# A change to a kernel

A Trainium2 kernel in raw Bass. Each change is traced through the code before it is run; then its result is given, and at the end why.

## The inputs

From the reference program:

~~~python
D_MODEL = 1024
BATCH = 1
SEQ = 256
DEPTH = 1
GRID_W = 64
CTX_LEN = 256
N_BRANCH = 3
D_BR = D_MODEL // 2
HY_ORDER = 2
HY_BANDS = 16
HY_POS_DIM = 1 + 2 * HY_BANDS
HY_FILTER_HID = 64
HY_DECAY_SLOW = 3.07
HY_DECAY_FAST = 15.35
FN_GROUPS = 4
FN_GROUP_W = D_BR // FN_GROUPS
ML_HEADS = 4
ML_HD = D_BR // ML_HEADS
ML_CHUNK = 128
ML_FGATE_LO = 3.0
ML_FGATE_HI = 6.0
P_HY = 3 * D_BR
P_FN = D_BR
P_ML = 4 * D_BR
P_MLG = 4 * ML_HEADS
P_GATE = N_BRANCH * D_MODEL
OFF_FN = P_HY
OFF_ML = OFF_FN + P_FN
OFF_MLG = OFF_ML + P_ML
OFF_GATE = OFF_MLG + P_MLG
P_TOT = OFF_GATE + P_GATE
MOE_GROUPS = 4
MOE_PER_GROUP = 4
MOE_EXPERTS = MOE_GROUPS * MOE_PER_GROUP
MOE_TOPK = 2
EXPERT_HID = D_MODEL // 4
EPS = 1e-6
DEPTH_2 = 2
HEAD_DIM = 64
D_MIX = D_MODEL
A_HEADS = (3 * D_MIX) // (8 * HEAD_DIM)
A_WIDTH = A_HEADS * HEAD_DIM
IDX_HEADS = 4
IDX_DIM = HEAD_DIM
DSA_TOPK_MAX = 256
B_HEADS = D_MIX // (4 * HEAD_DIM)
B_QK_DIM = HEAD_DIM // 2
B_WIDTH = B_HEADS * HEAD_DIM
def setup_inputs(seed=0):
    out = dict(first_inputs(seed))
    for name, value in second_inputs(seed + 1).items():
        if name != "x":
            out[name + "_2"] = value
    return out
def setup_inputs(seed=0):
    import zlib
    import numpy as np
    out = dict(_drawn_inputs(seed))
    spreads = {}
    factors = {'norm1_w': 3.059,
     'norm2_w': 5.322,
     'hy_f_freq': 3.845,
     'ml_conv_b': 8.0,
     'ml_norm_w': 5.69,
     'moe_rg_b': 8.0,
     'moe_re_b': 8.0,
     'diff_lambda_2': 3.7,
     'diff_subln_2': 8.0,
     'g_attn_2': 6.464,
     'g_ffn_2': 5.451,
     'g_final_2': 5.578}
    for name, (base, spread) in spreads.items():
        noise = np.random.default_rng([zlib.crc32(name.encode()), seed]).standard_normal(out[name].shape)
        drawn = base * np.exp(spread * noise) if base else spread * noise
        out[name] = __import__('jax').numpy.asarray(drawn.astype(out[name].dtype))
    for name, factor in factors.items():
        out[name] = (out[name] * factor).astype(out[name].dtype)
    return out
~~~

## The kernel

This version passes the check below. Parts that the changes do not touch are left out, as marked.

~~~python
import math
from contextlib import ExitStack
import concourse.bass as bass
import numpy as np
from concourse import mybir
F32 = mybir.dt.float32
I32 = mybir.dt.int32
ALU = mybir.AluOpType
ACT = mybir.ActivationFunctionType
AX = mybir.AxisListType
P = 128
T = 256
NT = T // P
D = 1024
KD = D // P
DBR = D // 2
NBR = DBR // P
NH = 4
GW, GR = 64, T // 64
ML0 = 3 * DBR + DBR
MLG0 = ML0 + 4 * DBR
GATE0 = MLG0 + 16
E1, E1H = 16, D // 4
FF = 2816
CH = 256
NCH = FF // CH
E2 = 8
A_H, B_H, C_H, HD = 6, 4, 6, 64
O_QA, O_KA, O_VA, O_QI, O_KI, O_WI = 0, 384, 448, 512, 768, 832
O_QB, O_KB, O_VB, O_QC, O_KC, O_VC, D_IN = 836, 1092, 1348, 1604, 1988, 2372, 2756
TOPK = T // 4
EPS, SUB_EPS = 1e-6, 1e-5
MASKED = -1e30
TAKEN = -3e38
ROUND = 12582912.0
TWO_PI = (6.28125, 0.0019350051879882812, 3.019916150957033e-07)
PI = 3.1415925
NS = 3
SLOT = 6144
CONST = {}
# ... lines 41 to 46 left out
NCONST = _at
COLS = [("c", "c", 0, 8), ("c_ctx", "c_ctx", 0, 8), ("c_2", "c_2", 0, 8), ("n1", "norm1_w", 0, 8), ("n2", "norm2_w", 0, 8),
# ... lines 49 to 53 left out
COL = {}
_at = 0
for _n, _s, _r, _k in COLS:
    COL[_n] = _at
    _at += _k
NCOLB = -(-_at // P)
def shape_constants():
    blob = np.zeros((P, NCONST), np.float32)
    def put(name, a):
        o, w = CONST[name]
        blob[: a.shape[0], o:o + w] = a.reshape(a.shape[0], w)
    def rows(a):
        return a.reshape(NT, P, -1).transpose(1, 0, 2)
# ... lines 67 to 93 left out
    put("inv", np.tile(np.concatenate(inv).astype(np.float32), (P, 1)))
    return blob
G1 = E1 // 4
NA = 12
STAGES = ([("ada0", 4, 0)] + 4 * [("ada0", 1, 0), ("in1", 1, 0)]
# ... lines 99 to 102 left out
TURNS = {4: ((0, 1, 2, 1), (0, 2, 1)), NCH: (tuple(c % NS for c in range(NCH)), (2, 0, 1))}
# ... lines 104 to 128 left out
        for _ in range(count):
# ... lines 130 to 135 left out
PLAN = unit_plan()
START = {}
USED = {}
# ... lines 139 to 146 left out
ZQ, ZK, ZFN = 12, 16, 20
R_Z, R_KF, R_KC, R_V1, R_OG, R_VT, ARENA = 0, 6144, 10240, 11264, 13328, 14352, 15376
R_H3, R_SQ, R_PQ, R_DEC, R_W3, R_EXP, R_ROWS = 0, 4096, 8192, 8192, 10240, 12288, 14336
R_PJ, R_FM, R_SM, R_PT, R_IX, R_SEL = 0, 5512, 10376, 12424, 13448, 13960
R_SG, R_AT, R_YA, R_HE, R_SE, R_ST, R_YE, R_IOTA = 0, 512, 1024, 3072, 4096, 4352, 4608, 5632
FM_COLS = (0, 128, 256, 384, 320, 512, 640, 768, 704, 836, 964, 1092, 1220, 1604, 1732, 1860, 1988, 2116, 2244)
FM_QA, FM_KA, FM_QI, FM_KI, FM_QB, FM_KB, FM_QC, FM_KC = 0, (3, 4), 5, (7, 8), 9, 11, 13, 16
NFM = len(FM_COLS)
JOBS = [(br, h0, n, qb) for br, h0, n in (("B", 0, 4), ("B", 4, 4), ("C", 0, 4), ("C", 4, 2), ("A", 0, 4), ("A", 4, 2))
        for qb in range(NT)]
RMS = ("ctx", "x1", "x2", "final1", "a0", "f0", "a1", "f1", "final2")
TRS = ("ctx", "x1", "x2", "a0", "f0", "a1", "f1")
PAIRS, TILE = {4: (0, 2, 1, 3), 2: (0, 1)}, {4: 1, 2: 2}
LAM_INIT = [0.8 - 0.6 * math.exp(-0.3 * l) for l in range(2)]
def build(nc, A, blob_in, out):
    with ExitStack() as ctx:
        def sb(name, shape, dt=F32):
            return ctx.enter_context(nc.sbuf_tensor(name, shape, dt))
        sems = {}
        def sem(name):
            if name not in sems:
                sems[name] = ctx.enter_context(nc.semaphore(name))
            return sems[name]
        ring = sb("ring", [P, NS, SLOT])
        blob = sb("blob", [P, NCONST])
# ... lines 172 to 174 left out
        hT = sb("hT", [P, KD, T])
        late = sb("late", [P, 2 * D])
# ... lines 177 to 191 left out
        modc = sb("modc", [P, 16])
        ga = sb("ga", [P, 16])
        gac = sb("gac", [P, 8])
        kn = sb("kn", [P, 8])
        st = sb("st", [P, 16])
# ... lines 197 to 216 left out
        ps = ctx.enter_context(nc.psum_tensor("ps", [P, 8, 512], F32))
        def const(name, n=P):
            o, w = CONST[name]
            return blob[0:n, o:o + w]
        def const2(name):
            return const(name).rearrange("p (b n) -> p b n", b=NT)
        def region(off, *shape):
            n = int(np.prod(shape))
            v = arena[:, off:off + n]
            if len(shape) == 1:
                return v
            names = "abcd"[:len(shape)]
            return v.rearrange(f"p ({' '.join(names)}) -> p {' '.join(names)}", **dict(zip(names, shape)))
        def col(name, k, n=1):
            return colv[:, COL[name] + k:COL[name] + k + n]
        ident = const("ident")
        vrows = region(R_ROWS, NCOLB, P)
# ... lines 234 to 245 left out
        xn2 = xn[:, :].rearrange("p (b n) -> p b n", b=NT)
        hTc = late[:, :].rearrange("p (k n) -> p k n", k=KD)
        all_ps = ps[:, :, :].rearrange("p b n -> p (b n)")
# ... lines 249 to 252 left out
        block = ctx.enter_context(nc.Block())
        @block.sync
        def _(sp):
            def enter(entry):
                s, free, _ = entry
                if free:
                    sp.wait_ge(used, free)
                return s
            def columns(s, src, width):
                dst = ring[:, s, 0:KD * width].rearrange("p (k n) -> p k n", k=KD)
                for a, b in ((0, 3), (3, 6), (6, 8)):
                    sp.dma_start(dst[:, a:b, :], src[a * P:b * P, :].rearrange("(k p) n -> p k n", p=P)).then_inc(full[s], 16)
            def chunk(s, wg, wu, wd):
                for i, w in enumerate((wg, wu)):
                    sp.dma_start(ring[:, s, i * 2048:(i + 1) * 2048].rearrange("p (k n) -> p k n", k=KD),
                                 w.rearrange("(k p) n -> p k n", p=P)).then_inc(full[s], 16)
                sp.dma_start(ring[:, s, 4096:SLOT].rearrange("p (k n) -> p k n", k=2),
                             wd.rearrange("(k p) n -> p k n", p=P)).then_inc(full[s], 16)
# ... lines 271 to 290 left out
            def gate_and_branch(s, j):
                k, half = divmod(j, 2)
                src = A["w_in"][0, :, GATE0 + j * 512:GATE0 + (j + 1) * 512]
                dst = ring[:, s, 0:4096].rearrange("p (k n) -> p k n", k=KD)
                for a in (0, 4):
                    sp.dma_start(dst[:, a:a + 4, :],
                                 src[a * P:(a + 4) * P, :].rearrange("(k p) n -> p k n", p=P)).then_inc(full[s], 16)
                sp.dma_start(ring[:, s, 4096:SLOT].rearrange("p (k n) -> p k n", k=NBR),
                             A["w_branch"][0, k, :, half * 512:(half + 1) * 512].rearrange("(k p) n -> p k n", p=P)
                             ).then_inc(full[s], 16)
# ... lines 301 to 308 left out
            with sp.Fori(0, G1) as i:
                for c, (s, free, _) in enumerate(entries):
                    sp.wait_ge(used, i * body + free)
                    e = i * body + c
                    chunk(s, *(w[bass.ds(e, 1)].rearrange("a k n -> (a k) n") for w in (g1, u1, d1)))
# ... lines 314 to 319 left out
            with sp.Fori(0, E2) as e:
                for c, (s, free, _) in enumerate(entries):
                    sp.wait_ge(used, e * body + free)
                    h = slice(c * CH, (c + 1) * CH)
                    chunk(s, g2[bass.ds(e, 1), :, h].rearrange("a k n -> (a k) n"),
                          u2[bass.ds(e, 1), :, h].rearrange("a k n -> (a k) n"),
                          d2[bass.ds(e, 1), h, :].rearrange("a k n -> (a k) n"))
            sp.wait_ge(sem("y_final"), 1)
            sp.dma_start(out[0].rearrange("(b p) d -> p b d", p=P), xn2).then_inc(sem("stored"), 16)
            sp.wait_ge(sem("stored"), 16)
        @block.gpsimd
        def _(pool):
            pool.dma_start(blob[:, :], blob_in).then_inc(sem("consts_in"), 16)
            for name, src, r0, n in COLS:
                a = A[src]
                flat = a.rearrange(" ".join("abcd"[:a.ndim]) + " -> (" + " ".join("abcd"[:a.ndim]) + ")") if a.ndim > 1 else a
                v = flat[r0 * P:(r0 + n) * P].rearrange("(r p) -> r p", p=P)
                at, done = COL[name], 0
                while done < n:
                    b, p = divmod(at + done, P)
                    m = min(n - done, P - p)
                    pool.dma_start(vrows[p:p + m, b, :], v[done:done + m, :]).then_inc(sem("cols_in"), 16)
                    done += m
            pool.dma_start(fw1[:, :], A["hy_f_w1"][0]).then_inc(sem("filter_in"), 16)
            pool.dma_start(fw2[:, :], A["hy_f_w2"][0]).then_inc(sem("filter_in"), 16)
            pool.dma_start(region(R_W3, 2048)[0:64, :], A["hy_f_w3"][0]).then_inc(sem("filter_in"), 16)
            for i, name in enumerate(("hy_f_b1", "hy_f_b2", "hy_f_freq")):
                pool.dma_start(fcol[:, i:i + 1], A[name][0].rearrange("(p a) -> p a", a=1), allow_slow_non_contiguous=True).then_inc(sem("filter_in"), 16)
            pool.dma_start(region(R_DEC, 2048), A["hy_decay"][0].rearrange("o d c -> (o d c)").partition_broadcast(P)
                           ).then_inc(sem("decay_in"), 16)
            pool.dma_start(hT[:, :, :].rearrange("p k n -> p (k n)").rearrange("p (b d) -> p b d", b=NT),
                           A["ctx"][0].rearrange("(b p) d -> p b d", p=P)).then_inc(sem("ctx_in"), 16)
            pool.dma_start(x[:, :, :], A["x"][0].rearrange("(b p) d -> p b d", p=P)).then_inc(sem("x_in"), 16)
            pool.dma_start(rowv[:, :], A["b_in"][0, ML0 + 2 * DBR:MLG0].partition_broadcast(P)).then_inc(sem("rows_in"), 16)
            pool.dma_start(mlnw[:, :], A["ml_norm_w"][0].partition_broadcast(P)).then_inc(sem("rows_in"), 16)
            pool.dma_start(gb[:, :], A["b_in"][0, MLG0:GATE0].rearrange("(g h) -> h g", h=NH), allow_slow_non_contiguous=True).then_inc(sem("rows_in"), 16)
            pool.dma_start(wmlg[:, :, :], A["w_in"][0, :, MLG0:GATE0].rearrange("(k p) n -> p k n", p=P)).then_inc(sem("rows_in"), 16)
            pool.dma_start(rb1[:, 0:4], A["moe_rg_b"][0].partition_broadcast(P)).then_inc(sem("rows_in"), 16)
            pool.dma_start(rb1[:, 4:20], A["moe_re_b"][0].partition_broadcast(P)).then_inc(sem("rows_in"), 16)
            pool.dma_start(rw1[:, :, 0:4], A["moe_rg_w"][0].rearrange("(k p) n -> p k n", p=P)).then_inc(sem("rows_in"), 16)
            pool.dma_start(rw1[:, :, 4:20], A["moe_re_w"][0].rearrange("(k p) n -> p k n", p=P)).then_inc(sem("rows_in"), 16)
            pool.dma_start(rw2[:, :, :], A["w_router_2"][0].rearrange("(k p) n -> p k n", p=P)).then_inc(sem("rows_in"), 16)
            pool.dma_start(subln[:, :, :].rearrange("p a b -> p (a b)"),
                           A["diff_subln_2"].rearrange("a b -> (a b)").partition_broadcast(P)).then_inc(sem("rows_in"), 16)
            pool.dma_start(lamr[:, :, :, :].rearrange("p a b c -> p (a b c)"),
                           A["diff_lambda_2"].rearrange("a b c -> (a b c)").partition_broadcast(P)).then_inc(sem("rows_in"), 16)
            pool.dma_start(posi[:, :], A["positions_2"][0].rearrange("(b p) -> p b", p=P), allow_slow_non_contiguous=True).then_inc(sem("rows_in"), 16)
            pool.wait_ge(sem("ml_gates"), 1)
            pool.dma_start(late[:, 0:D], A["norm_f_w"].partition_broadcast(P)).then_inc(sem("late_in"), 16)
            pool.dma_start(late[:, D:2 * D], A["g_final_2"].partition_broadcast(P)).then_inc(sem("late_in"), 16)
        N_COLS_IN = sum(1 + (COL[n] // P != (COL[n] + k - 1) // P) for n, _, _, k in COLS)
        N_ROWS_IN = 12
        @block.tensor
        def _(pe):
            mm = nc.tensor.matmul
            def unit(entry):
                s, _, n = entry
                pe.wait_ge(full[s], DMA3 * n)
                return s
            def w512(s, k, a=0, n=512, width=512):
                return ring[:, s, k * width + a:k * width + a + n]
            def ada(a, u, bank):
                pe.wait_ge(sem("ada_sum"), NA * a + u + 1)
                s = PLAN[f"ada{a}"][0][u][0]
                for i in range(2 if a == 0 and u < 4 else 1):
                    for m in range(4):
                        o = 64 * i + 4 * u + m
                        last = mm(ps[:, bank, o:o + 1], ring[:, s, 4096 + i * 512 + m * P:4096 + i * 512 + (m + 1) * P],
                                  const("ones")[:, 0:1], start=True, stop=True)
                last.then_inc(used, 1)
            def gate_rows(a):
                pe.wait_ge(sem("diag"), a + 1)
                for g in range(16):
                    last = mm(ps[:, 4 + g // 4, (g % 4) * P:(g % 4 + 1) * P], const("ones"), xn[:, g * P:(g + 1) * P],
                              start=True, stop=True)
                last.then_inc(sem("gaterow_mm"), 1)
            pe.wait_ge(sem("consts_in"), 16)
            pe.wait_ge(sem("cols_in"), 16 * N_COLS_IN)
            total = sum(k for *_, k in COLS)
            for b in range(NCOLB):
                n = min(P, total - b * P)
                last = nc.tensor.transpose(ps[:, 0, b * P:b * P + n], vrows[0:n, b, :], ident[0:n, 0:n])
            last.then_inc(sem("cols_t"), 1)
            pe.wait_ge(sem("filter_in"), 96)
# ... lines 404 to 430 left out
            for o in range(2):
                for ri, table in enumerate(("cs", "ss")):
                    for m in range(NT):
                        for b in range(NT):
                            last = mm(ps[:, 4 * o + 2 * ri + m, :], const2(table)[:, b, m * P:(m + 1) * P], pq[:, b, o, ri, :],
                                      start=b == 0, stop=b == NT - 1)
            last.then_inc(sem("spectra_mm"), 1)
            pe.wait_ge(sem("spectra_in"), 1)
            def turn(name):
                i = TRS.index(name)
                for b in range(NT):
                    pe.wait_ge(sem("normed"), NT * i + b + 1)
                    for k in range(KD):
                        last = nc.tensor.transpose(ps[:, 4 + k // 2, (k % 2) * T + b * P:(k % 2) * T + (b + 1) * P],
                                                   xn2[:, b, k * P:(k + 1) * P], ident)
                last.then_inc(sem("turned"), 1)
            def columns_by(s, src, bank, second=None):
                for m in range(4):
                    if m == 2 and second:
                        pe.wait_ge(*second)
                    for k in range(KD):
                        last = mm(ps[:, bank + m // 2, (m % 2) * T:(m % 2 + 1) * T], w512(s, k, m * P, P), src[:, k, :],
                                  start=k == 0, stop=k == KD - 1)
                return last
            def rows_by(s, src, bank, n=512, second=None):
                for b in range(NT):
                    if b and second:
                        pe.wait_ge(*second)
                    for k in range(KD):
                        last = mm(ps[:, bank + b, 0:n], src[:, k, b * P:(b + 1) * P], w512(s, k, 0, n, n),
                                  start=k == 0, stop=k == KD - 1)
                return last
            turn("ctx")
            pe.wait_ge(sem("hT_ready"), 2)
            turn("x1")
            pe.wait_ge(sem("hT_ready"), 4)
            entries = PLAN["in1"][0]
            for g in range(4):
                ada(0, 4 + g, 2 * g + 1)
                s = unit(entries[g])
                columns_by(s, hT, 2 * g, (sem("mod_in"), 2 + g)).then_inc(used, 1)
            s = unit(entries[4])
            pe.wait_ge(sem("z_in"), 1)
            columns_by(s, hT, 0).then_inc(sem("k_mm"), 1)
            pe.wait_ge(sem("z_in"), 2)
            columns_by(s, hTc, 2).then_inc(used, 1)
            pe.wait_ge(sem("z_in"), 3)
            ada(0, 8, 5)
            s = unit(entries[5])
            columns_by(s, hT, 4, (sem("mod_in"), 6)).then_inc(used, 1)
            s = unit(entries[6])
            pe.wait_ge(sem("z_in"), 4)
            rows_by(s, hT, 6).then_inc(sem("vo_mm"), 1)
            pe.wait_ge(sem("z_in"), 5)
            rows_by(s, hTc, 0).then_inc(used, 1)
            pe.wait_ge(sem("z_in"), 6)
            ada(0, 9, 3)
            s = unit(entries[7])
            rows_by(s, hT, 2, second=(sem("mod_in"), 7)).then_inc(used, 1)
            pe.wait_ge(sem("rows_in"), 16 * N_ROWS_IN)
            pe.wait_ge(sem("z_in"), 7)
# ... lines 492 to 601 left out
            def out_proj(name, src):
                for half, entry in enumerate(PLAN[name][0]):
                    if name == "out1":
                        ada(1, 9 + half, 4 + half)
                    s = unit(entry)
                    rows_by(s, src, 2 * half).then_inc(used, 1)
# ... lines 608 to 638 left out
                def gather(j):
                    pe.wait_ge(ready, j + 1)
                    for k in range(KD):
                        for b in range(NT):
                            mm(ps[:, 4 + k // 4, (k % 4) * P:(k % 4 + 1) * P], xn2[:, b, k * P:(k + 1) * P], sel[:, b, :],
                               start=b == 0, stop=b == NT - 1)
                    for b in range(NT):
                        last = mm(ps[:, 6, 0:experts], sel[:, b, :], comb[:, b, bass.ds(j * experts, experts)],
                                  start=b == 0, stop=b == NT - 1)
                    last.then_inc(sem(f"{name}_gathered"), 1)
                def spread(j):
                    pe.wait_ge(y, j * experts + 1)
                    pe.wait_ge(selt_in, j + 1)
                    pe.wait_ge(sem(f"{name}_weights"), j + 1)
                    for b in range(NT):
                        for half in range(2):
                            last = mm(ps[:, 4 + 2 * b + half, :], selT[:, b * P:(b + 1) * P], ye[:, half * 512:(half + 1) * 512],
                                      start=True, stop=True)
                    last.then_inc(sem(f"{name}_spread"), 1)
# ... lines 658 to 682 left out
            def router(rw, n, i):
                for b in range(NT):
                    for k in range(KD):
                        last = mm(ps[:, 3, b * 32:b * 32 + n], hT[:, k, b * P:(b + 1) * P], rw[:, k, :],
                                  start=k == 0, stop=k == KD - 1)
                last.then_inc(sem("router_mm"), 1)
# ... lines 689 to 692 left out
            pe.wait_ge(sem("hT_ready"), 6)
# ... lines 694 to 696 left out
            for l in range(2):
                pe.wait_ge(sem("block_done"), l + 1)
                turn(f"a{l}")
                pe.wait_ge(sem("hT_ready"), 8 + 4 * l)
# ... lines 701 to 755 left out
                for j, (br, h0, n, qb) in enumerate(JOBS):
# ... lines 757 to 759 left out
                    heads = n // 2 if br == "B" else n
                    pe.wait_ge(sem("probs"), done + 1)
                    if j == 0:
                        pe.wait_ge(sem("ix_in"), 2 * (l + 1))
# ... lines 764 to 768 left out
                    last.then_inc(sem("pt_mm"), 1)
                    pe.wait_ge(sem("pt_in"), done + 1)
                    if j >= 2:
                        pe.wait_ge(sem("o_in"), done - 1)
                    for i in range(heads):
                        v_ = {"A": O_VA, "B": O_VB + (h0 // 2 + i) * HD, "C": O_VC + (h0 + PAIRS[n][i]) * HD}[br]
# ... lines 775 to 786 left out
                turn(f"f{l}")
                pe.wait_ge(sem("hT_ready"), 10 + 4 * l)
                if l == 0:
                    for c, entry in enumerate(PLAN["ff"][0]):
                        ada(2, c, 2)
                        s = unit(entry)
                        chunk_mm(s, hidden + 2 * c + 2, c == 0, c == NCH - 1, (sem("hT_ready"), 10))
# ... lines 794 to 797 left out
        @block.scalar
        def _(act):
            ac = nc.scalar.activation
            def sqrt_of(i, width, src, dst):
                act.wait_ge(sem("ms"), i)
                ac(dst, src, ACT.Sqrt).then_inc(sem("std"), 1)
            def turned(n, dst, gain, shift):
                act.wait_ge(sem("turned"), n)
                for k in range(KD // 2, KD):
                    last = ac(dst[:, k, :], ps[:, 4 + k // 2, (k % 2) * T:(k % 2 + 1) * T], ACT.Identity,
                              bias=shift[:, k:k + 1], scale=gain[:, k:k + 1])
                last.then_inc(sem("hT_ready"), 1)
            act.wait_ge(sem("cols"), 1)
            ac(cact[:, :], col("c", 0, 24), ACT.Silu).then_inc(sem("c_act"), 1)
            for i in range(2):
                act.wait_ge(sem("filter_a"), i + 1)
# ... lines 814 to 824 left out
            ac(sinn[:, :, :], ang[:, 2, :, :], ACT.Sin)
            ac(cosn[:, :, :], ang[:, 3, :, :], ACT.Sin).then_inc(sem("rope_in"), 1)
            act.wait_ge(sem("kn_in"), 1)
            ac(kn[:, :], kn[:, :], ACT.Sqrt).then_inc(sem("kn_sqrt"), 1)
            std = st[:, 2:4]
            sqrt_of(1, 2, st[:, 0:2], std)
            turned(1, hTc, gac, modc)
            sqrt_of(2, 2, st[:, 0:2], std)
            turned(2, hT, ga, mod)
            for g, (dst, b0, bank) in enumerate(((z[:, 0:4], 0, 0), (z[:, 4:8], 4, 2), (z[:, 8:12], 8, 4), (z[:, 12:16], 16, 6),
                                                 (z[:, 16:20], 20, 0), (kc, 20, 2), (z[:, 20:24], 12, 4))):
                if g == 4:
                    act.wait_ge(sem("k_mm"), 1)
# ... lines 838 to 844 left out
            act.wait_ge(sem("fnet_mm"), 1)
            ac(xn[:, :], all_ps[:, 0:2048], ACT.Copy).then_inc(sem("fnet_in"), 1)
            act.wait_ge(sem("fnet_mm"), 2)
            ac(z[:, ZFN:ZFN + 4, :], ps[:, 4:6, :].rearrange("p b (a n) -> p (b a) n", a=2), ACT.Copy).then_inc(sem("fnet_in"), 1)
            for o in range(2):
                act.wait_ge(sem("hy_t"), o + 1)
                ac(vt, ps[:, 0:2, :], ACT.Copy).then_inc(sem("hy_rows"), 1)
                if o == 0:
                    act.wait_ge(sem("conv_qk"), 1)
# ... lines 854 to 869 left out
            act.wait_ge(sem("ml_t"), 1)
            ac(z[:, ZQ:ZQ + 4, :], ps[:, 2:4, :].rearrange("p b (a n) -> p (b a) n", a=2), ACT.Copy).then_inc(sem("ml_yT"), 1)
            for j in range(6):
                k, half = divmod(j, 2)
# ... lines 874 to 880 left out
            def chunk_silu(n, cols=T):
                for hb in range(2):
                    act.wait_ge(sem("gu_mm"), n - 1 + hb)
                    act.wait_ge(sem("act_ready"), n - 1 + hb)
                    ac(region(R_SG, 2, T)[:, hb, 0:cols], ps[:, hb, 0:cols], ACT.Silu).then_inc(sem("gate_silu"), 1)
            def moe_silu(i, units, hidden):
                act.wait_ge(sem("flag"), i + 1)
                over = act.value_load(flags[P - 1:P, i:i + 1], min_val=0, max_val=1)
                with act.If(over > 0):
                    with act.Fori(0, units) as c:
                        chunk_silu(c * 2 + hidden + 2)
                with act.Else():
                    with act.Fori(0, units) as c:
                        chunk_silu(c * 2 + hidden + 2, P)
                act.drain()
# ... lines 896 to 904 left out
            for l in range(2):
                sqrt_of(6 + 3 * l, 2, st[:, 0:2], std)
                turned(4 + 2 * l, hT, ga, mod)
                for j, (c, w) in enumerate(IN2_COLS):
                    act.wait_ge(used, USED[f"in2_{l}"][j])
                    bank = 2 * (j % 4)
                    ac(region(R_PJ, NT, D_IN)[:, :, c:c + w], ps[:, bank:bank + 2, 0:w], ACT.Copy).then_inc(sem("pj_in"), 1)
                n_t = -(-NFM // 4)
                fm = region(R_FM, NFM, T)
                for q in range(n_t):
                    act.wait_ge(sem("fm_mm"), n_t * l + q + 1)
                    n = min(4, NFM - 4 * q)
                    src = ps[:, 2 * (q % 2):2 * (q % 2) + 2, :].rearrange("p b (a n) -> p (b a) n", a=2)
                    ac(fm[:, 4 * q:4 * q + n, :], src[:, 0:n, :], ACT.Copy).then_inc(sem("fm_in"), 1)
                for qb in range(NT):
                    act.wait_ge(sem("ix_mm"), NT * l + qb + 1)
# ... lines 921 to 927 left out
                def exps(j):
                    _, _, n, qb = JOBS[j]
                    ns = (qb + 1) * P
                    act.wait_ge(sem("row_max"), len(JOBS) * l + j + 1)
                    for i in range(n):
                        last = ac(sm[:, j % 2, i, 0:ns], sm[:, j % 2, i, 0:ns], ACT.Exp, bias=amx[:, j % 2, i:i + 1],
                                  accum_out=asum[:, j % 2, i:i + 1])
                    last.then_inc(sem("exped"), 1)
# ... lines 936 to 962 left out
        def _(dve):
            v = nc.vector
            fence = dve.drain
            def bc(ap, *shape):
                return ap.to_broadcast(list(shape))
            def reduce_angle(r, a, k):
                v.tensor_scalar(k, a, 1.0 / (2 * math.pi), ROUND, ALU.mult, ALU.add)
                fence()
                v.tensor_scalar(k, k, ROUND, None, ALU.subtract)
                fence()
                v.scalar_tensor_tensor(r, k, -TWO_PI[0], a, ALU.mult, ALU.add)
                fence()
                v.scalar_tensor_tensor(r, k, -TWO_PI[1], r, ALU.mult, ALU.add)
                fence()
                v.scalar_tensor_tensor(r, k, -TWO_PI[2], r, ALU.mult, ALU.add)
                fence()
                return v.tensor_scalar(r, r, PI, -PI, ALU.min, ALU.max)
            def ada_sum(a, u):
                s, _, n = PLAN[f"ada{a}"][0][u]
                dve.wait_ge(full[s], DMA3 * n)
                vectors = (0, 8) if a == 0 and u < 4 else (0,) if a == 0 else (16,)
                for k in range(KD):
                    if k:
                        fence()
                    for i, c in enumerate(vectors):
                        acc = ring[:, s, 4096 + i * 512:4096 + (i + 1) * 512]
                        w = ring[:, s, k * 512:(k + 1) * 512]
                        if k == 0:
                            last = v.tensor_scalar(acc, w, cact[:, c:c + 1], None, ALU.mult)
                        else:
                            last = v.scalar_tensor_tensor(acc, w, cact[:, c + k:c + k + 1], acc, ALU.mult, ALU.add)
                last.then_inc(sem("ada_sum"), 1)
            def mod_in(a, u0, u1, bank):
                dve.wait_ge(used, USED[f"ada{a}"][u1 - 1])
                if a == 0 and u0 == 0:
                    v.tensor_copy(modc[:, :], ps[:, bank, 64:80])
                v.tensor_copy(modn[:, 4 * u0:4 * u1], ps[:, bank, 4 * u0:4 * u1]).then_inc(sem("mod_in"), 1)
# ... lines 1000 to 1046 left out
            dve.wait_ge(sem("filter_ssum"), 1)
            v.tensor_scalar(kn[:, :], ps[:, 1, 0:8], EPS, None, ALU.add).then_inc(sem("kn_in"), 1)
            dve.wait_ge(sem("kn_sqrt"), 1)
            v.reciprocal(kn[:, :], kn[:, :])
            dve.wait_ge(sem("lam_exp"), 1)
            for l in range(2):
                v.tensor_scalar(lamt[:, 4 + l:5 + l], lamt[:, 2 * l:2 * l + 1], lamt[:, 2 * l + 1:2 * l + 2], LAM_INIT[l],
                                ALU.subtract, ALU.add)
            mod_in(0, 0, 4, 3)
            ada_sum(0, 4)
            dve.wait_ge(sem("spectra_mm"), 1)
            v.tensor_copy(region(R_KF, 4096), all_ps[:, :]).then_inc(sem("spectra_in"), 1)
            v.memset(v1[:, :, :, P:P + 1], 1.0)
            def ada_first(a, gain):
                fence()
                v.tensor_tensor(mod[:, 0:16], modn[:, 0:16], col(f"ab{a}", 0, 16), ALU.add)
                fence()
                v.scalar_tensor_tensor(ga[:, 0:8], mod[:, 8:16], 1.0, col(gain, 0, 8), ALU.add, ALU.mult)
                fence()
            def ada_rest(a, gain):
                fence()
                v.tensor_tensor(mod[:, 16:48], modn[:, 16:48], col(f"ab{a}", 16, 32), ALU.add)
                fence()
                v.scalar_tensor_tensor(ga[:, 8:16], mod[:, 32:40], 1.0, col(gain, 0, 8), ALU.add, ALU.mult)
                fence()
            def gate_rows(a):
                for g in range(16):
                    c = 16 + g if g < 8 else 32 + g
                    last = v.tensor_scalar(xn[:, g * P:(g + 1) * P], ident, mod[:, c:c + 1], None, ALU.mult)
                last.then_inc(sem("diag"), 1)
                dve.wait_ge(sem("gaterow_mm"), a + 1)
                v.tensor_copy(grow[:, :, :].rearrange("p a n -> p (a n)"), all_ps[:, 2048:4096]).then_inc(sem("gaterow_in"), 1)
                fence()
            def rstd(i, src):
                for b in range(NT):
                    v.tensor_tensor_reduce(xn2[:, b, :], src[:, b, :], src[:, b, :], 1.0, 0.0, ALU.mult, ALU.add, st[:, b:b + 1])
                fence()
                v.tensor_scalar(st[:, 0:2], st[:, 0:2], 1.0 / D, EPS, ALU.mult, ALU.add).then_inc(sem("ms"), 1)
                dve.wait_ge(sem("std"), i)
                v.reciprocal(st[:, 4:6], st[:, 2:4])
                fence()
            def norm(i, src, n, dst, gain, shift):
                rstd(i, src)
                for b in range(NT):
                    v.tensor_scalar(xn2[:, b, :], src[:, b, :], st[:, 4 + b:5 + b], None, ALU.mult).then_inc(sem("normed"), 1)
                dve.wait_ge(sem("turned"), n)
                for k in range(KD // 2):
                    last = v.tensor_scalar(dst[:, k, :], ps[:, 4 + k // 2, (k % 2) * T:(k % 2 + 1) * T],
                                           gain[:, k:k + 1], shift[:, k:k + 1], ALU.mult, ALU.add)
                last.then_inc(sem("hT_ready"), 1)
            ada_first(0, "n1")
            v.tensor_tensor(modc[:, :], modc[:, :], col("ab0", 0, 16), ALU.add)
            fence()
            v.scalar_tensor_tensor(gac[:, :], modc[:, 8:16], 1.0, col("n1", 0, 8), ALU.add, ALU.mult)
            fence()
            dve.wait_ge(sem("ctx_in"), 16)
            norm(1, hT[:, :, :].rearrange("p k n -> p (k n)").rearrange("p (b d) -> p b d", b=NT), 1, hTc, gac, modc)
            dve.wait_ge(sem("x_in"), 16)
            norm(2, x, 2, hT, ga, mod)
            def conv(blocks, j0, w, wcount, bias, acc):
                acc = acc.rearrange("p (a r c) -> p a r c", a=2, c=GW)
                grids = [z[:, bass.ds(b + j0, 1), :].rearrange("p a (r c) -> p (a r) c", c=GW) for b in blocks]
                def tap(b, t):
                    return colv[:, bass.ds(b + t * wcount + COL[w], 1)]
                for a, b in enumerate(blocks):
                    v.tensor_copy(acc[:, a], colv[:, bass.ds(b + COL[bias], 1)].unsqueeze(2).to_broadcast([P, GR, GW]))
                fence()
                for dr in (-1, 0, 1):
                    for dc in (-1, 0, 1):
                        if dr == dc == 0:
                            continue
                        ro, co = slice(max(0, -dr), GR - max(0, dr)), slice(max(0, -dc), GW - max(0, dc))
                        ri, ci = slice(max(0, dr), GR - max(0, -dr)), slice(max(0, dc), GW - max(0, -dc))
                        for a, b in enumerate(blocks):
                            v.scalar_tensor_tensor(acc[:, a, ro, co], grids[a][:, ri, ci], tap(b, (dr + 1) * 3 + dc + 1),
                                                     acc[:, a, ro, co], ALU.mult, ALU.add)
                        fence()
                for a, b in enumerate(blocks):
                    v.scalar_tensor_tensor(grids[a], grids[a], tap(b, 4), acc[:, a], ALU.mult, ALU.add)
                fence()
# ... lines 1127 to 1139 left out
            def v_in(sb0, bank):
                for b in range(NT):
                    last = v.tensor_tensor(v1[:, sb0 + b, :, 0:P], ps[:, bank + b, :].rearrange("p (h n) -> p h n", h=NH),
                                           rowv[:, 0:DBR].rearrange("p (h n) -> p h n", h=NH), ALU.add)
                last.then_inc(sem("vo_in"), 1)
# ... lines 1145 to 1222 left out
            def scans(dst, src, op, second):
                v.tensor_tensor_scan(dst[:, 0, :], src[:, 0, :], second(src[:, 0, :]), 0.0, op, op)
                v.tensor_tensor_scan(dst[:, 1, 0:T][:, ::-1], src[:, 1, 0:T][:, ::-1], second(src[:, 1, 0:T][:, ::-1]), 0.0, op, op)
                fence()
                v.tensor_tensor_scan(dst[:, 1, T:2 * T][:, ::-1], src[:, 1, T:2 * T][:, ::-1],
                                     second(src[:, 1, T:2 * T][:, ::-1]), dst[:, 1, 0:1], op, op)
                fence()
# ... lines 1230 to 1241 left out
            def weight_args(j):
                h, d = divmod(j, 2)
                w = xn[:, (j % 2) * 1024:(j % 2 + 1) * 1024].rearrange("p (s n) -> p s n", s=4)
                if j >= 2:
                    dve.wait_ge(sem("ml_pv"), j - 1)
                for s in range(4):
                    c = (d * 4 + s) * 4 + h
                    last = v.tensor_scalar(w[:, s, :], ps[:, 2 + 2 * d + h // 2, (h % 2) * T:(h % 2 + 1) * T], gcol[:, c:c + 1], 0.0,
                                           ALU.add, ALU.min)
                last.then_inc(sem("ml_w"), 1)
# ... lines 1252 to 1291 left out
            v.tensor_scalar(st[:, 0:8], st[:, 0:8], 1.0 / P, EPS, ALU.mult, ALU.add).then_inc(sem("ms"), 1)
            dve.wait_ge(sem("std"), 3)
# ... lines 1294 to 1317 left out
            def out_add(stage):
                for half in range(2):
                    h = slice(half * 512, (half + 1) * 512)
                    if stage == "out1":
                        mod_in(1, 9 + half, 10 + half, 4 + half)
                        ada_sum(1, 10 + half)
                    dve.wait_ge(used, USED[stage][half])
                    v.tensor_tensor(xn2[:, :, h], ps[:, 2 * half:2 * half + 2, :], bc(grow[:, 0, h].unsqueeze(1), P, NT, 512), ALU.mult)
                    fence()
                    v.tensor_tensor(x[:, :, h], x[:, :, h], xn2[:, :, h], ALU.add)
                fence()
            def first_of(dst, val, m, n, eq, cs):
                v.tensor_scalar(eq, val, m, None, ALU.is_equal)
                fence()
                v.tensor_tensor_scan(cs, eq, const("zero")[:, 0:n], 0.0, ALU.add, ALU.add)
                fence()
                v.scalar_tensor_tensor(dst, cs, 1.0, eq, ALU.is_equal, ALU.mult)
                fence()
            def top2(b, val, n):
                r = rt[:, b, :]
                v.tensor_reduce(r[:, 32:33], val, AX.X, ALU.max)
                fence()
                first_of(r[:, 48:48 + n], val, r[:, 32:33], n, r[:, 64:64 + n], r[:, 72:72 + n])
                v.scalar_tensor_tensor(r[:, 80:80 + n], r[:, 48:48 + n], TAKEN, val, ALU.mult, ALU.add)
                fence()
                v.tensor_reduce(r[:, 33:34], r[:, 80:80 + n], AX.X, ALU.max)
                fence()
                first_of(r[:, 56:56 + n], r[:, 80:80 + n], r[:, 33:34], n, r[:, 64:64 + n], r[:, 72:72 + n])
                v.tensor_tensor(r[:, 30:31], r[:, 33:34], r[:, 32:33], ALU.subtract).then_inc(sem("rt_max"), 1)
# ... lines 1347 to 1403 left out
            def chunk_act(n, cols=T):
                for hb in range(2):
                    dve.wait_ge(sem("gate_silu"), n - 1 + hb)
                    v.tensor_tensor(region(R_AT, 2, T)[:, hb, 0:cols], region(R_SG, 2, T)[:, hb, 0:cols],
                                    ps[:, hb, cols:2 * cols], ALU.mult).then_inc(sem("act_ready"), 1)
            def moe_act(name, i, jobs, experts, chunks, hidden):
# ... lines 1410 to 1421 left out
                def select(j):
                    for b in range(NT):
                        last = v.tensor_scalar(sel[:, b, :], iota, slots[:, b, bass.ds(j, 1)], None, ALU.is_equal)
                    last.then_inc(sem(f"{name}_sel"), 1)
                def he_in(j):
                    dve.wait_ge(sem(f"{name}_gathered"), j + 1)
                    for k in range(KD):
                        last = v.tensor_scalar(he[:, k, :], ps[:, 4 + k // 4, (k % 4) * P:(k % 4 + 1) * P],
                                               ga[:, 8 + k:9 + k], mod[:, 24 + k:25 + k], ALU.mult, ALU.add)
                    last.then_inc(sem(f"{name}_he"), 1)
                def weights_in():
                    v.tensor_copy(wslot[:, 0:experts], ps[:, 6, 0:experts]).then_inc(sem(f"{name}_weights"), 1)
                def add(j):
                    dve.wait_ge(sem(f"{name}_spread"), j + 1)
                    v.tensor_tensor(ya, ya, ps[:, 4:8, :].rearrange("p (b a) n -> p b (a n)", b=NT), ALU.add
                                    ).then_inc(sem(f"{name}_added"), 1)
                with dve.If(over > 0):
                    v.memset(ya, 0.0).then_inc(sem(f"{name}_y_read"), 1)
                    with dve.Fori(0, jobs) as j:
                        for c in range(body):
# ... lines 1442 to 1450 left out
                    fence()
                    ffn_add(ya).then_inc(sem("block_done"), 1)
                with dve.Else():
                    v.memset(ya, 0.0)
# ... lines 1455 to 1459 left out
                    with dve.Fori(0, jobs) as j:
                        for c in range(body):
# ... lines 1462 to 1464 left out
                            if c % chunks == chunks - 1:
                                x_ = c // chunks
                                fence()
                                if c == 0:
                                    dve.wait_ge(sem(f"{name}_spread"), j + 1)
                                dve.wait_ge(used, j * body + START[name] + c + 1)
                                if x_ == 0:
# ... lines 1472 to 1478 left out
                            elif c == 1:
                                dve.wait_ge(sem(f"{name}_placed"), j + 1)
                                v.tensor_copy(selT, ps[:, 7, 0:T]).then_inc(sem(f"{name}_selT"), 1)
                                select(j + 1)
                        fence()
                        weights_in()
                    add(jobs)
                    fence()
                    ffn_add(ya).then_inc(sem("block_done"), 1)
                fence()
            def ffn_add(src):
                v.tensor_tensor(xn2, src, bc(grow[:, 1, :].unsqueeze(1), P, NT, D), ALU.mult)
                fence()
                return v.tensor_tensor(x[:, :, :], x[:, :, :], xn2, ALU.add)
            out_add("out1")
# ... lines 1494 to 1503 left out
            for l in range(2):
# ... lines 1505 to 1626 left out
                fence()
                v.tensor_scalar(st[:, 0:8], st[:, 0:8], 1.0 / HD, SUB_EPS, ALU.mult, ALU.add).then_inc(sem("ms"), 1)
                dve.wait_ge(sem("std"), 7 + 3 * l)
                v.reciprocal(st[:, 8:16], st[:, 8:16])
                fence()
# ... lines 1632 to 1644 left out
                if l == 0:
# ... lines 1646 to 1649 left out
                    hidden += 2 * NCH
                    ffn_add(ps[:, 4:8, :].rearrange("p (b a) n -> p b (a n)", b=NT)).then_inc(sem("block_done"), 1)
                    fence()
            router2()
            moe_act("moe2", 1, E2, 1, NCH, hidden)
            rstd(12, x)
            dve.wait_ge(sem("late_in"), 32)
            for b in range(NT):
                last = v.scalar_tensor_tensor(xn2[:, b, :], x[:, b, :], st[:, 4 + b:5 + b], late[:, D:2 * D], ALU.mult, ALU.mult)
            last.then_inc(sem("y_final"), 1)
_INS = ["x", "c", "ctx", "c_ctx", "ada_w", "ada_b", "norm1_w", "norm2_w", "w_in", "b_in", "hy_conv_w", "hy_conv_b", "hy_f_w1",
        "hy_f_b1", "hy_f_w2", "hy_f_b2", "hy_f_w3", "hy_f_freq", "hy_decay", "hy_skip", "ml_conv_w", "ml_conv_b",
        "ml_norm_w", "w_branch", "w_out", "moe_rg_w", "moe_rg_b", "moe_re_w", "moe_re_b", "moe_w_gate", "moe_w_up",
        "moe_w_down", "norm_f_w", "c_2", "positions_2", "w_in_2", "w_out_2", "diff_lambda_2", "diff_subln_2",
        "w_ada_2", "b_ada_2", "g_attn_2", "g_ffn_2", "w_ff_gate_2", "w_ff_up_2", "w_ff_down_2", "w_router_2",
        "w_exp_gate_2", "w_exp_up_2", "w_exp_down_2", "g_final_2"]
def kernel(**inputs):
# ... lines 1667 to 1670 left out
    for name in _INS:
        a = np.ascontiguousarray(inputs[name])
        arrays[f"in_{name}"] = a
        aps[name] = nc.dram_tensor(f"in_{name}", a.shape, mybir.dt.from_np(a.dtype), kind="ExternalInput").ap()
    aps["b_in_gate"] = aps["b_in"][:, GATE0:GATE0 + 3 * D]
    arrays["in_tables"] = shape_constants()
    tables = nc.dram_tensor("in_tables", (P, NCONST), F32, kind="ExternalInput").ap()
    out = nc.dram_tensor("out_y", (1, T, D), F32, kind="ExternalOutput").ap()
# ... lines 1679 to 1682 left out
~~~

## The check

Each version is built for the chip and then run in the instruction-level simulator with its race detector on. The run must end, and the outputs must be finite and agree with the reference within bounds. A version can fail by a data race, a semaphore race, a deadlock, NaN or inf, wrong values, a read of memory that it has not written, or a refusal by the build. The simulator fills memory that was never written with NaN and refuses most reads of bytes that still belong to an earlier tile.

## Change 1, to the kernel above

~~~diff
--- before.py
+++ after.py
@@ -324,9 +324,10 @@
                     chunk(s, g2[bass.ds(e, 1), :, h].rearrange("a k n -> (a k) n"),
                           u2[bass.ds(e, 1), :, h].rearrange("a k n -> (a k) n"),
                           d2[bass.ds(e, 1), h, :].rearrange("a k n -> (a k) n"))
-            sp.wait_ge(sem("y_final"), 1)
-            sp.dma_start(out[0].rearrange("(b p) d -> p b d", p=P), xn2).then_inc(sem("stored"), 16)
-            sp.wait_ge(sem("stored"), 16)
+            for b in range(NT):
+                sp.wait_ge(sem("y_final"), b + 1)
+                sp.dma_start(out[0, b * P:(b + 1) * P, :], xn2[:, b, :]).then_inc(sem("stored"), 16)
+            sp.wait_ge(sem("stored"), 16 * NT)
         @block.gpsimd
         def _(pool):
             pool.dma_start(blob[:, :], blob_in).then_inc(sem("consts_in"), 16)
@@ -435,7 +436,7 @@
                             last = mm(ps[:, 4 * o + 2 * ri + m, :], const2(table)[:, b, m * P:(m + 1) * P], pq[:, b, o, ri, :],
                                       start=b == 0, stop=b == NT - 1)
             last.then_inc(sem("spectra_mm"), 1)
-            pe.wait_ge(sem("spectra_in"), 1)
+            pe.wait_ge(sem("spectra_in"), 2)
             def turn(name):
                 i = TRS.index(name)
                 for b in range(NT):
@@ -828,6 +829,8 @@
             ac(kn[:, :], kn[:, :], ACT.Sqrt).then_inc(sem("kn_sqrt"), 1)
             std = st[:, 2:4]
             sqrt_of(1, 2, st[:, 0:2], std)
+            act.wait_ge(sem("spectra_mm"), 1)
+            ac(region(R_KF + 2048, 2048), all_ps[:, 2048:4096], ACT.Copy).then_inc(sem("spectra_in"), 1)
             turned(1, hTc, gac, modc)
             sqrt_of(2, 2, st[:, 0:2], std)
             turned(2, hT, ga, mod)
@@ -1054,8 +1057,31 @@
                                 ALU.subtract, ALU.add)
             mod_in(0, 0, 4, 3)
             ada_sum(0, 4)
+            def rstd(i, src):
+                for b in range(NT):
+                    v.tensor_tensor_reduce(xn2[:, b, :], src[:, b, :], src[:, b, :], 1.0, 0.0, ALU.mult, ALU.add, st[:, b:b + 1])
+                fence()
+                v.tensor_scalar(st[:, 0:2], st[:, 0:2], 1.0 / D, EPS, ALU.mult, ALU.add).then_inc(sem("ms"), 1)
+                dve.wait_ge(sem("std"), i)
+                v.reciprocal(st[:, 4:6], st[:, 2:4])
+                fence()
+            def norm_rows(i, src):
+                rstd(i, src)
+                for b in range(NT):
+                    v.tensor_scalar(xn2[:, b, :], src[:, b, :], st[:, 4 + b:5 + b], None, ALU.mult).then_inc(sem("normed"), 1)
+            def norm(i, src, n, dst, gain, shift):
+                norm_rows(i, src)
+                norm_columns(n, dst, gain, shift)
+            def norm_columns(n, dst, gain, shift):
+                dve.wait_ge(sem("turned"), n)
+                for k in range(KD // 2):
+                    last = v.tensor_scalar(dst[:, k, :], ps[:, 4 + k // 2, (k % 2) * T:(k % 2 + 1) * T],
+                                           gain[:, k:k + 1], shift[:, k:k + 1], ALU.mult, ALU.add)
+                last.then_inc(sem("hT_ready"), 1)
+            dve.wait_ge(sem("ctx_in"), 16)
+            norm_rows(1, hT[:, :, :].rearrange("p k n -> p (k n)").rearrange("p (b d) -> p b d", b=NT))
             dve.wait_ge(sem("spectra_mm"), 1)
-            v.tensor_copy(region(R_KF, 4096), all_ps[:, :]).then_inc(sem("spectra_in"), 1)
+            v.tensor_copy(region(R_KF, 2048), all_ps[:, 0:2048]).then_inc(sem("spectra_in"), 1)
             v.memset(v1[:, :, :, P:P + 1], 1.0)
             def ada_first(a, gain):
                 fence()
@@ -1077,30 +1103,12 @@
                 dve.wait_ge(sem("gaterow_mm"), a + 1)
                 v.tensor_copy(grow[:, :, :].rearrange("p a n -> p (a n)"), all_ps[:, 2048:4096]).then_inc(sem("gaterow_in"), 1)
                 fence()
-            def rstd(i, src):
-                for b in range(NT):
-                    v.tensor_tensor_reduce(xn2[:, b, :], src[:, b, :], src[:, b, :], 1.0, 0.0, ALU.mult, ALU.add, st[:, b:b + 1])
-                fence()
-                v.tensor_scalar(st[:, 0:2], st[:, 0:2], 1.0 / D, EPS, ALU.mult, ALU.add).then_inc(sem("ms"), 1)
-                dve.wait_ge(sem("std"), i)
-                v.reciprocal(st[:, 4:6], st[:, 2:4])
-                fence()
-            def norm(i, src, n, dst, gain, shift):
-                rstd(i, src)
-                for b in range(NT):
-                    v.tensor_scalar(xn2[:, b, :], src[:, b, :], st[:, 4 + b:5 + b], None, ALU.mult).then_inc(sem("normed"), 1)
-                dve.wait_ge(sem("turned"), n)
-                for k in range(KD // 2):
-                    last = v.tensor_scalar(dst[:, k, :], ps[:, 4 + k // 2, (k % 2) * T:(k % 2 + 1) * T],
-                                           gain[:, k:k + 1], shift[:, k:k + 1], ALU.mult, ALU.add)
-                last.then_inc(sem("hT_ready"), 1)
             ada_first(0, "n1")
             v.tensor_tensor(modc[:, :], modc[:, :], col("ab0", 0, 16), ALU.add)
             fence()
             v.scalar_tensor_tensor(gac[:, :], modc[:, 8:16], 1.0, col("n1", 0, 8), ALU.add, ALU.mult)
             fence()
-            dve.wait_ge(sem("ctx_in"), 16)
-            norm(1, hT[:, :, :].rearrange("p k n -> p (k n)").rearrange("p (b d) -> p b d", b=NT), 1, hTc, gac, modc)
+            norm_columns(1, hTc, gac, modc)
             dve.wait_ge(sem("x_in"), 16)
             norm(2, x, 2, hT, ga, mod)
             def conv(blocks, j0, w, wcount, bias, acc):
@@ -1482,9 +1490,10 @@
                                 select(j + 1)
                         fence()
                         weights_in()
-                    add(jobs)
-                    fence()
-                    ffn_add(ya).then_inc(sem("block_done"), 1)
+                    ffn_add(ya)
+                    fence()
+                    dve.wait_ge(sem(f"{name}_spread"), jobs + 1)
+                    ffn_add(ps[:, 4:8, :].rearrange("p (b a) n -> p b (a n)", b=NT)).then_inc(sem("block_done"), 1)
                 fence()
             def ffn_add(src):
                 v.tensor_tensor(xn2, src, bc(grow[:, 1, :].unsqueeze(1), P, NT, D), ALU.mult)
@@ -1655,8 +1664,8 @@
             rstd(12, x)
             dve.wait_ge(sem("late_in"), 32)
             for b in range(NT):
-                last = v.scalar_tensor_tensor(xn2[:, b, :], x[:, b, :], st[:, 4 + b:5 + b], late[:, D:2 * D], ALU.mult, ALU.mult)
-            last.then_inc(sem("y_final"), 1)
+                v.scalar_tensor_tensor(xn2[:, b, :], x[:, b, :], st[:, 4 + b:5 + b], late[:, D:2 * D], ALU.mult, ALU.mult
+                                       ).then_inc(sem("y_final"), 1)
 _INS = ["x", "c", "ctx", "c_ctx", "ada_w", "ada_b", "norm1_w", "norm2_w", "w_in", "b_in", "hy_conv_w", "hy_conv_b", "hy_f_w1",
         "hy_f_b1", "hy_f_w2", "hy_f_b2", "hy_f_w3", "hy_f_freq", "hy_decay", "hy_skip", "ml_conv_w", "ml_conv_b",
         "ml_norm_w", "w_branch", "w_out", "moe_rg_w", "moe_rg_b", "moe_re_w", "moe_re_b", "moe_w_gate", "moe_w_up",
~~~

### Trace

1. Hunks in order.
 - Sync tail: one store of `xn2` becomes two stores of `xn2[:, b, :]`. They wait on `y_final` at 1 and 2, and `stored` ends at 32.
 - PE: the wait on `spectra_in` rises from 1 to 2.
 - ScalarE: after `sqrt_of(1, ...)` comes a wait on `spectra_mm`, then a copy of PSUM banks 4-7 to arena columns 8192 to 10240, with an increment of `spectra_in`.
 - VectorE: `rstd`, `norm_rows`, `norm_columns` and `norm` are defined earlier. `norm_rows(1, ctx)` now runs before the spectra copy. The VectorE copy shrinks to banks 0-3, arena columns 6144 to 8192.
 - VectorE: the old definitions go, and the context norm after `gac` becomes `norm_columns(1, hTc, gac, modc)`.
 - `moe_act` Else branch: `add(jobs)` is replaced by `ffn_add(ya)`, a fence, a wait on `{name}_spread` at jobs + 1, and `ffn_add(ps[:, 4:8, :])`.
 - VectorE tail: each of the two final products increments `y_final`.

2. Output stores. VectorE writes `xn2[:, 0, :]`, `y_final` = 1; then `xn2[:, 1, :]`, `y_final` = 2. Store 0 reads only columns 0 to 1023 while VectorE writes 1024 to 2047, so the bytes are disjoint. Source and destination are both 128 by 1024. Both DMAs share `stored`, and the Trainium skill (DMA page) warns that two DMAs in flight on one semaphore make an intermediate value meaningless. The only wait is `sp.wait_ge(sem("stored"), 16 * NT)` = 32, the full sum, so the warning does not bite.

3. Spectra copy, PSUM side. The spectra matmuls write bank `4 * o + 2 * ri + m`, so o = 0 fills banks 0-3 and o = 1 fills 4-7. Both readers wait on `spectra_mm` at 1. VectorE reads 0-3 and ScalarE reads 4-7, so no bank is shared. PE's next PSUM writes are those of `turn("ctx")`, into banks 4 to 7, behind `pe.wait_ge(sem("spectra_in"), 2)`. Only two increments are printed, one per engine, so 2 requires both. The bank question closes.

4. Spectra copy, SBUF side. ScalarE writes arena 8192 to 10240. `R_PQ` starts at 8192, and `pq` is what PE reads in the spectra matmuls. These have completed when `spectra_mm` arrives, as the increment sits on the last matmul and matmuls complete in program order. `R_DEC` shares the start, but `pq` was already written over it. `region(R_KF + 2048, 2048)` gives exactly the upper half of the old destination. The overwrite closes.

5. Does the new order deadlock? VectorE: `ada_sum(0, 4)`, wait `ctx_in`, `rstd(1)` raises `ms` to 1, then waits for `std` 1. ScalarE: after `kn_sqrt`, `sqrt_of(1)` waits `ms` 1 and raises `std` to 1, and only then waits for `spectra_mm`. `kn_sqrt` needs `kn_in`, which VectorE raised earlier. Neither engine waits on `spectra_mm` before serving the other. PE's lines 404 to 430, ahead of the spectra matmuls, are left out; VectorE's earlier increments keep their order. No printed cycle exists.

6. Early `norm_rows(1)`: its source is `hT`, loaded with `ctx_in`, and the wait for 16 moved along with it. It writes `xn2` and `st[:, 0:2]`, `st[:, 4:6]`. Whether the filter stage uses `xn` as scratch lies in left-out lines; nothing is claimed from that.

7. What did the old position of `norm(1, ...)` order? The old sequence was `ada_first(0, "n1")`, the add into `modc`, fence, the write of `gac`, fence, then the norm with its two `normed` increments. PE's `turn("ctx")` waits for `normed` at 1 and 2, raises `turned` to 1, and ScalarE's `turned(1, hTc, gac, modc)` waits for that. So `gac` and `modc` reached ScalarE through the chain `normed`, `turned`.

8. New sequence on VectorE:
 - `norm_rows(1, ...)`: `normed` reaches 2.
 - Wait `spectra_mm`, copy banks 0-3, `spectra_in` + 1.
 - `v.memset(v1...)`.
 - `ada_first(0, "n1")`: fence, `mod`, fence, `ga`, fence.
 - `v.tensor_tensor(modc[:, :], modc[:, :], col("ab0", 0, 16), ALU.add)`, fence.
 - `v.scalar_tensor_tensor(gac[:, :], modc[:, 8:16], 1.0, ...)`, fence.
 - `norm_columns(1, hTc, gac, modc)`.

 Both `normed` increments and the `spectra_in` increment come before the writes of `modc` and `gac`.

9. Could another wait still order ScalarE behind those writes? PE in `turn("ctx")` needs `spectra_in` >= 2 and `normed` >= 1, then 2. All of these can be met while VectorE has not begun `modc`. After 16 transposes, `last.then_inc(sem("turned"), 1)`. ScalarE then runs `act.wait_ge(sem("turned"), n)` with n = 1, and the next instruction is `ac(dst[:, k, :], ..., bias=shift[:, k:k + 1], scale=gain[:, k:k + 1])`, with `shift` = `modc` and `gain` = `gac`, k = 4 to 7. Its preceding waits are `ms` 1 and `spectra_mm` 1, both earlier than the writes. No semaphore is raised by the `modc` or `gac` instructions, and VectorE's fences order only VectorE. The Trainium skill (overview) says the engines run in parallel and synchronize only through semaphores. ScalarE's reads of `modc[:, 4:8]` and `gac[:, 4:8]` are therefore unordered with VectorE's writes of the same bytes.

10. Does timing rescue it? VectorE's few narrow operations may well finish before 16 transposes do, so the values may come out right in practice. The race detector judges ordering, and none exists. A finite or correct value does not close this.

11. The second norm: `ga` and `mod` are written in `ada_first`, before `norm(2, ...)` raises `normed` to 3 and 4, and `turned(2)` follows those. That one is ordered. VectorE's own use of `gac` in `norm_columns` sits behind its fence. PE's reuse of banks 4-7 in `turn("x1")` waits for `hT_ready` 2, which is one from each engine.

12. Mixture tail. `ffn_add(ya)` puts `ya * grow` in `xn2`, fences, and adds to `x`; the new fence separates the second use. The second call reads banks 4-7 after `{name}_spread` at jobs + 1, the same count that `add(jobs)` waited for. It has one PSUM input, which is legal on VectorE. By distributivity the sum is unchanged up to rounding. The removed `{name}_added` increment may have a waiter in the left-out lines of `moe_mm`; that cannot be settled and adds nothing to the finding. It would in any case be met much later than the context norm.

13. Weighing. The output stores, the bank split and the mixture arithmetic close on printed lines. The certain fault is that `turned(1, hTc, gac, modc)` on ScalarE lost the edge from VectorE's writes of `modc` and `gac` when the `normed` increments moved ahead of them. It is met early in the run and on every schedule as an unordered pair. The forecast is a data race on `modc` or `gac`.

Verdict before the run: it fails with a data race (chance of passing: 4 in 100).

### Result

The version failed with a data race.

~~~text
RaceCondition: Single-core race (core 0)
READ(modc) without proper synchronization with prior op WRITE(modc) which is DVE instruction #136, but this READ is only synchronized with DVE instructions through #132.
Prior Instruction I-5832 : DVE TensorTensor out=[dt.float32@modc_set:[[16, 128], [1, 16]]] in=[dt.float32@modc_set:[[16, 128], [1, 16]], dt.float32@colv_set+100:[[512, 128], [1, 16]]] op=AluOpType.add 
Current Instruction I-5057 : ACT Activation wait:S[turned]>=1 out=[dt.float32@late_set+1024:[[2048, 128], [1, 256]]] in=[dt.float32@ps_set+3072:[[4096, 128], [1, 256]], dt.float32@modc_set+4:[[16, 128], [1, 1]], dt.float32@gac_set+4:[[8, 128], [1, 1]], 0] func=ActivationFunctionType.Identity 
~~~

## Why change 1 failed

Another version passed the same check. Against the failing version (the hunks that bear on the fault; 5 others are left out):

~~~diff
--- before.py
+++ after.py
@@ -831,6 +835,7 @@
             sqrt_of(1, 2, st[:, 0:2], std)
             act.wait_ge(sem("spectra_mm"), 1)
             ac(region(R_KF + 2048, 2048), all_ps[:, 2048:4096], ACT.Copy).then_inc(sem("spectra_in"), 1)
+            act.wait_ge(sem("gains"), 1)
             turned(1, hTc, gac, modc)
             sqrt_of(2, 2, st[:, 0:2], std)
             turned(2, hT, ga, mod)
@@ -1106,7 +1111,7 @@
             ada_first(0, "n1")
             v.tensor_tensor(modc[:, :], modc[:, :], col("ab0", 0, 16), ALU.add)
             fence()
-            v.scalar_tensor_tensor(gac[:, :], modc[:, 8:16], 1.0, col("n1", 0, 8), ALU.add, ALU.mult)
+            v.scalar_tensor_tensor(gac[:, :], modc[:, 8:16], 1.0, col("n1", 0, 8), ALU.add, ALU.mult).then_inc(sem("gains"), 1)
             fence()
             norm_columns(1, hTc, gac, modc)
             dve.wait_ge(sem("x_in"), 16)
~~~

The context norm was split. `norm_rows(1, ...)` now raises `normed` to 2, and VectorE raises its `spectra_in` increment, before `v.tensor_tensor(modc[:, :], modc[:, :], col("ab0", 0, 16), ALU.add)` and the write of `gac`. In `turn("ctx")` PE needs only `normed` and `spectra_in` before it raises `turned`. ScalarE's `turned(1, hTc, gac, modc)` then reads `shift[:, k:k + 1]` with only those events behind it.

The pair is named: I-5832 writes `modc`, and I-5057 waits for `S[turned]>=1` and reads `modc_set+4`, the k = 4 column. With drains uncounted, the spectra copy, memset, `mod`, `ga` and `modc` writes are consecutive, so #132 is likely the copy and #136 the `modc` add. In the kernel before change 1 both writes preceded the `normed` increments.

The repair adds `.then_inc(sem("gains"), 1)` to the `gac` write and `act.wait_ge(sem("gains"), 1)` before `turned(1, ...)`. The one increment, on the later `gac` write, covers both writes, so this is a cure. The rule is from the Trainium skill's overview: engines run in parallel and synchronize only through semaphores. A chip has the same gap: ScalarE could take `modc` without its `ab0` term, or `gac` before its write. How often timing would hide it is not run.

The trace in hindsight. The forecast was right, cause included. Steps 8 and 9 decided it: they list both `normed` increments and `spectra_in` ahead of the `modc` and `gac` writes, then find no other wait before ScalarE's reads. The message confirms the `modc` half; the `gac` half follows from the same code but is not reported.

Recounted: 2 × 8 = 16 transposes; k = 4 reads bank 6, and 6 × 512 = 3072, as the message prints.

Steps 4, 5, 6 and 12 touched left-out lines (`pq`, PE's filter stage, `xn` as scratch, a waiter on `{name}_added`). The printed hunks of the passing version still show ScalarE's half of the spectra copy and `norm_columns(1, hTc, gac, modc)`. Five of its hunks are left out, so whether it keeps the mixture tail of step 12 is not shown, and that question stays open. The trace named no second fault.

To carry over. When a norm is split so that its row half runs earlier, check every operand another engine reads after the column half's semaphore, such as gain and shift, for a producer that the moved increments used to cover.
